# A change to a kernel

A Trainium2 kernel in Tile. Each change is traced through the code before it is run; then its result is given, and at the end why.

## The inputs

From the reference program:

~~~python
D_MODEL = 1024
BATCH = 1
SEQ = 256
DEPTH = 1
N_MIXERS = 3
N_MEM = 256
MIX_WIDTH = (3 * D_MODEL) // 4
XATTN_HEADS = 4
XATTN_WIDTH = D_MODEL - MIX_WIDTH
XATTN_HEAD_DIM = XATTN_WIDTH // XATTN_HEADS
CAT_WIDTH = MIX_WIDTH + XATTN_WIDTH
S5_GROUP = 16
S5_GROUPS = MIX_WIDTH // S5_GROUP
S5_STATE = 64
S5_DT_MIN = 1e-3
S5_DT_MAX = 1e-1
S5_IN = MIX_WIDTH
ML_HEADS = 4
ML_QK = MIX_WIDTH // 2
ML_DQK = ML_QK // ML_HEADS
ML_DV = MIX_WIDTH // ML_HEADS
ML_CONV = 4
ML_CHUNK = 64
ML_IN = 2 * ML_QK + 2 * MIX_WIDTH + 2 * ML_HEADS
RET_HEADS = 4
RET_QK = MIX_WIDTH // 2
RET_DQK = RET_QK // RET_HEADS
RET_DV = MIX_WIDTH // RET_HEADS
RET_CHUNK = 128
RET_IN = 2 * RET_QK + 2 * MIX_WIDTH
ROPE_BASE = 10000.0
N_EXPERTS = 32
TOP_K = 4
D_EXPERT = D_MODEL
SWIGLU_LIMIT = 7.0
SWIGLU_ALPHA = 1.702
MOE_BLOCK = 256
DEEPNORM_ALPHA = (2.0 * DEPTH) ** 0.25
DEEPNORM_BETA = (8.0 * DEPTH) ** -0.25
LN_EPS = 1e-5
kernel_name = 'hybrid_s5_mlstm_retention_moe_deepnorm'
~~~

The reference program's inputs, by name, type and shape:

~~~text
x: float32 [1, 256, 1024]
mem: float32 [1, 256, 1024]
positions: int32 [1, 256]
mem_w_k: float32 [1024, 256]
mem_w_v: float32 [1024, 256]
l0_w_in: float32 [1024, 1024]
l0_s5_a_re: float32 [48, 64]
l0_s5_a_im: float32 [48, 64]
l0_s5_log_dt: float32 [48]
l0_s5_b_re: float32 [48, 64, 16]
l0_s5_b_im: float32 [48, 64, 16]
l0_s5_c_re: float32 [48, 16, 64]
l0_s5_c_im: float32 [48, 16, 64]
l0_s5_d: float32 [768]
l0_s5_w_glu: float32 [768, 768]
l0_s5_b_glu: float32 [768]
l1_w_in: float32 [1024, 2568]
l1_ml_conv_q: float32 [4, 384]
l1_ml_conv_k: float32 [4, 384]
l1_ml_b_i: float32 [4]
l1_ml_b_f: float32 [4]
l1_ml_norm_g: float32 [768]
l2_w_in: float32 [1024, 2560]
l2_ret_norm_g: float32 [768]
l3_w_in: float32 [1024, 1024]
l3_s5_a_re: float32 [48, 64]
l3_s5_a_im: float32 [48, 64]
l3_s5_log_dt: float32 [48]
l3_s5_b_re: float32 [48, 64, 16]
l3_s5_b_im: float32 [48, 64, 16]
l3_s5_c_re: float32 [48, 16, 64]
l3_s5_c_im: float32 [48, 16, 64]
l3_s5_d: float32 [768]
l3_s5_w_glu: float32 [768, 768]
l3_s5_b_glu: float32 [768]
w_out: float32 [1, 1024, 1024]
ln1_g: float32 [1, 1024]
ln1_b: float32 [1, 1024]
ln2_g: float32 [1, 1024]
ln2_b: float32 [1, 1024]
router_w: float32 [1, 1024, 32]
router_b: float32 [1, 32]
exp_w_gu: float32 [1, 32, 1024, 2048]
exp_b_gu: float32 [1, 32, 2048]
exp_w_down: float32 [1, 32, 1024, 1024]
exp_b_down: float32 [1, 32, 1024]
~~~

## The kernel

This version passes the check below. Parts that the changes do not touch are left out, as marked.

~~~python
import math
from contextlib import ExitStack
import concourse.bass as bass
import concourse.tile as tile
from concourse import mybir
from concourse.masks import make_identity
from concourse._compat import with_exitstack
F32 = mybir.dt.float32
I32 = mybir.dt.int32
U32 = mybir.dt.uint32
AF = mybir.ActivationFunctionType
ALU = mybir.AluOpType
AX = mybir.AxisListType
P = 128
D = 1024
NT = 256
KT = D // P
MIX = 768
NG, NS, NH = 48, 64, 16
Q, NC = 8, 32
NE = 32
CAP = 64
ALPHA = 2.0 ** 0.25
LN_EPS = 1e-5
MISS = 8192.0
ROWS = 2
NBIG = 22
# ... lines 28 to 33 left out
RND = 12582912.0
# ... lines 35 to 66 left out
):
    nc = tc.nc
    V, S, PE, G, SP = nc.vector, nc.scalar, nc.tensor, nc.gpsimd, nc.sync
    keep = ctx.enter_context(tc.tile_pool(name="keep", bufs=1))
    big = ctx.enter_context(tc.tile_pool(name="big", bufs=1)).tile([P, NBIG * 2048], F32, tag="big", name="big")
    psum = ctx.enter_context(tc.tile_pool(name="psum", bufs=8, space=bass.MemoryType.PSUM))
    dram = ctx.enter_context(tc.tile_pool(name="dram", bufs=1, space=bass.MemoryType.DRAM))
    pre = ExitStack()
    prep = pre.enter_context(tc.tile_pool(name="pre", bufs=1))
# ... lines 76 to 83 left out
    def big_tile(name):
        k = slot_of[name]
        return big[:, 2048 * k : 2048 * (k + 1)]
    ring = [2 * k + n for k in (0, 1, 2, 3, 4, 6, 8, 7, 9, 5) for n in range(0, 2, ROWS)]
    def next_block():
        ring.append(ring.pop(0))
        return big[:, 2048 * ring[-1] : 2048 * (ring[-1] + ROWS)]
    def bank(name):
        return psum.tile([P, 512], F32, tag="ps", name=name)
    def small(name, shape=(P, NG), dt=F32):
        return prep.tile(list(shape), dt, tag=name, name=name)
    def keep_t(name, shape, dt=F32):
        return keep.tile(list(shape), dt, tag=name, name=name)
    last_of = {}
    def pin(ins):
        key = (ins.ins.engine, id(nc.cur_bb.bb))
        if key in last_of:
            tc.add_manual_dep(
                ins.ins, last_of[key],
                mybir.DependencyInfo(mybir.DependencyClass.NoSync, mybir.DependencyReason.DATA), reason="order",
            )
        last_of[key] = ins.ins.name
        return ins
    class Ordered:
        def __init__(self, eng):
            self.eng = eng
        def __getattr__(self, name):
            f = getattr(self.eng, name)
            return lambda *a, **k: pin(f(*a, **k))
    S = Ordered(S)
    V = Ordered(V)
    SP = Ordered(SP)
    def mm(o, lhsT, rhs, start, stop, shared=False):
        pin(PE.matmul(o, lhsT, rhs, start=start, stop=stop, skip_group_check=shared))
    def tr(o, in_, idn=None):
        pin(PE.transpose(o, in_, ident if idn is None else idn))
    def tt(o, x0, x1, op, eng=None):
        return (eng or V).tensor_tensor(out=o, in0=x0, in1=x1, op=op)
    def ts(o, x0, s1, op0, s2=None, op1=ALU.bypass, eng=None):
        return (eng or V).tensor_scalar(out=o, in0=x0, scalar1=s1, scalar2=s2, op0=op0, op1=op1)
    def stt(o, x0, s, x1, op0, op1):
        return V.scalar_tensor_tensor(out=o, in0=x0, scalar=s, in1=x1, op0=op0, op1=op1)
    ones = keep_t("ones", (P, P))
    V.memset(ones, 1.0)
    ident = keep_t("ident", (P, P))
    make_identity(nc, ident)
    def busy(n):
        ps = bank("busy") if n else None
        for _ in range(n):
            mm(ps[:, 0:P], ones, ones, True, True)
# ... lines 134 to 151 left out
        rows = w_in[2 * k2 * P : (2 * k2 + 2) * P, :].rearrange("(k p) n -> p k n", p=P)
# ... lines 153 to 180 left out
    same = small("same", (P, NH))
# ... lines 182 to 197 left out
    for hf, eng in ((0, V.tensor_copy), (1, S.copy)):
# ... lines 199 to 212 left out
        def take():
            t = big_tile(name)
            pad.append(t[:, 0 : 768 + NH])
            o = [t[:, 784 * k : 784 * k + 768].rearrange("p (g h) -> p g h", h=NH) for k in range(2)]
            for h8, ps in enumerate(banks):
                v = ps[:, 0 : 8 * NG].rearrange("p (h g) -> p g h", h=8)
                hs = slice(8 * h8, 8 * h8 + 8)
                a_of(o[0][:, :, hs], v)
                for q in range(2):
                    pq, pr = slice(64 * q, 64 * q + 64), slice(64 - 64 * q, P - 64 * q)
                    b_of(o[1][pq, :, hs], v[pr], pq)
            return o
        return take
    dbg("@xT", None)
    def transposed(name, src):
        t = big_tile(name).rearrange("p (k n) -> p k n", k=KT)
        for i in range(2):
            for k4 in range(2):
                ps = bank(f"{name}{i}{k4}")
                for k in range(4):
                    kt = 4 * k4 + k
                    tr(ps[:, P * k : P * k + P], src[:, i, kt * P : (kt + 1) * P])
                S.copy(t[:, 4 * k4 : 4 * k4 + 4, i * P : (i + 1) * P], ps.rearrange("p (k n) -> p k n", k=4))
        return t
# ... lines 237 to 240 left out
    def project(k0, k1):
        for kt in range(k0, k1):
            for q in range(6):
                mm(
                    ups[q // 2][:, NT * (q % 2) : NT * (q % 2) + NT], win[kt][:, P * q : P * q + P], xT[:, kt, :],
                    kt == 0 and q % 2 == 0, kt == KT - 1, True,
                )
# ... lines 248 to 273 left out
    def together(*chains):
        chains = list(chains)
        while chains:
            chains = [c for c in chains if next(c, chains) is not chains]
    dt, mag, tmp = small("dt"), small("mag"), small("tmp")
    den, num, co_re, co_im = small("den"), small("num"), small("co_re"), small("co_im")
    def denominator():
        yield tt(den, lam_re, lam_re, ALU.mult)
        yield tt(tmp, lam_im, lam_im, ALU.mult)
        yield tt(den, den, tmp, ALU.add)
        yield V.reciprocal(den, den)
    together(dve_exp(dt, par[:, 2, :], "ea"), denominator())
    ang, kf, r1, r2, sgn = small("ang"), small("kf"), small("r1"), small("r2"), small("sgn")
    sn, cs, kh, dl = small("sn"), small("cs"), small("kh"), small("dl")
    def series(o, coef, last):
        yield ts(o, r2, coef[-1], ALU.mult)
        for ck in coef[-2:0:-1]:
            yield stt(o, o, ck, r2, ALU.add, ALU.mult)
        yield stt(o, o, coef[0], last, ALU.add, ALU.mult)
# ... lines 293 to 303 left out
        for _ in range(6):
# ... lines 305 to 311 left out
    def sign():
        for _ in range(3):
            yield
        yield ts(kh, kf, 0.5, ALU.mult, RND, ALU.add)
        yield ts(kh, kh, RND, ALU.subtract, -2.0, ALU.mult)
        yield tt(kh, kh, kf, ALU.add)
        yield tt(kh, kh, kh, ALU.mult)
        yield ts(sgn, kh, -2.0, ALU.mult, 1.0, ALU.add)
    def magnitude():
        yield tt(dl, dt, lam_re, ALU.mult)
        yield from dve_exp(mag, dl, "eb")
    together(angle(), sign(), magnitude())
    def cmul(o_re, o_im, x_re, x_im, y_re, y_im, t1, t2):
        tt(t1, x_re, y_re, ALU.mult)
        tt(t2, x_im, y_im, ALU.mult)
        tt(o_re, t1, t2, ALU.subtract)
        tt(t1, x_re, y_im, ALU.mult)
        tt(t2, x_im, y_re, ALU.mult)
        tt(o_im, t1, t2, ALU.add)
# ... lines 331 to 354 left out
        for o, src in ((cv[pa, 0], cs), (cv[pa, 1], sn), (mv_[pa], mag)):
            G.tensor_copy(o, src[pa].rearrange("p (r a) -> p a r", a=2)[:, a])
    for _ in range(3):
# ... lines 358 to 383 left out
    ud = dram.tile([MIX, NT], F32, tag="ud", name="ud")
    SP.dma_start(ud.rearrange("(q p) n -> p q n", p=P), ut.rearrange("p q s c -> p q (s c)"))
    dbg("@M1A", None)
    ptmp = [big_tile(f"ptmp{k}") for k in range(2)]
    def power(name, j, k0, m, pt, eng=G):
        gs = slice(16 * j, 16 * j + 16)
        o = big_tile(name)
        for dst, mat, tb in ((o, m[0], tab[0]), (ptmp[pt], m[1], tab[1])):
            tt(
                dst.rearrange("p (g k h) -> p g k h", g=16, k=Q),
                mat[:, gs, :].unsqueeze(2).to_broadcast([P, 16, Q, NH]),
                tb[:, gs, k0 : k0 + Q].unsqueeze(3).to_broadcast([P, 16, Q, NH]), ALU.mult,
            )
        if eng is not None:
            tt(o, o, ptmp[pt], ALU.add, eng)
        return o
    def groups(ts_):
        return [t[:, P * g : P * g + P] for t in ts_ for g in range(16)]
# ... lines 402 to 406 left out
    def load_wo(k2):
        t = big_tile(f"wo{k2}").rearrange("p (k n) -> p k n", k=2)
        if k2 == 3:
            SP.dma_start(t, w_out[0, MIX:D, :].rearrange("(k p) n -> p k n", p=P))
        elif k2 < 2:
            SP.dma_start(t, ov[0:P, 2 * k2 : 2 * k2 + 2, :])
        else:
            op = ov[P:192].rearrange("r (q e) n -> e r q n", e=2)
            for e in range(2):
                SP.dma_start(t[64 * e : 64 * e + 64], op[e])
        return [t[:, 0, :], t[:, 1, :]]
# ... lines 418 to 433 left out
    def proj(name, o, lhs_of, rhs_of, qs=(0, 1)):
        ps = bank(f"{name}{qs[0]}")
        for q in qs:
            for kt in range(KT):
                mm(ps[:, NT * q : NT * q + NT], lhs_of(q, kt), rhs_of(q, kt), kt == 0, kt == KT - 1)
        S.copy(o[:, qs[0] : qs[-1] + 1], ps.rearrange("p (q n) -> p q n", q=2)[:, qs[0] : qs[-1] + 1])
# ... lines 440 to 443 left out
    def load_wgl(k2):
        t = big_tile(f"wgl{k2}")[:, 0:1536].rearrange("p (k n) -> p k n", k=2)
        if k2 < 2:
            SP.dma_start(t, gv[0:P, 2 * k2 : 2 * k2 + 2, :])
        else:
            gp = gv[P:192].rearrange("r (q e) n -> e r q n", e=2)
            for e in range(2):
                SP.dma_start(t[64 * e : 64 * e + 64], gp[e])
        return [t[:, 0, :], t[:, 1, :]]
# ... lines 453 to 459 left out
        ps = bank(f"kb{b}")
# ... lines 461 to 479 left out
    def cmul4(o_re, o_im, x_re, x_im, y_re, y_im, t):
        yield tt(t[0], x_re, y_re, ALU.mult)
        yield tt(t[1], x_im, y_im, ALU.mult)
        yield tt(t[2], x_re, y_im, ALU.mult)
        yield tt(t[3], x_im, y_re, ALU.mult)
        yield tt(o_re, t[0], t[1], ALU.subtract)
        yield tt(o_im, t[2], t[3], ALU.add)
    def sq(o, i_):
        return cmul4(o[:, 0], o[:, 1], i_[:, 0], i_[:, 1], i_[:, 0], i_[:, 1], s4)
# ... lines 489 to 510 left out
    for b in range(3):
        for a in range(2):
            ps = bank(f"kc{b}{a}")
            for l in range(4):
                tr(ps[:, P * l : P * l + P], kr[:, 4 * b + l, NH - NH * a : NH - NH * a + P])
            S.copy(tv[b][:, :, Q - 1 - a, :], ps.rearrange("p (g h) -> p g h", h=2 * NH)[:, :, 0:NH])
    def shifted(b):
        for m, rows in ((1, ((32, 64), (64, 96), (96, 128))), (2, ((64, 128),)), (3, ((96, 128),))):
            for r0, r1 in rows:
                S.copy(
                    tv[b][r0:r1, :, Q - 2 - 2 * m : Q - 2 * m, :],
                    tv[b][r0 - 32 * m : r1 - 32 * m, :, Q - 2 : Q, :],
                )
    tj = [tz[(g % 12) // 4][:, P * (4 * (g % 4) + g // 12) :][:, 0:P] for g in range(NG)]
    shifted(0)
    dbg("@KM1", None)
    proj("kps", kT, lambda q, kt: wk[:, kt, P * q : P * q + P], lambda q, kt: memT[:, kt, :], (1,))
    dbg("@LG1", None)
    wgl += load_wgl(1)
    dbg("@SM", None)
    scores = []
    for i in range(2):
        sc = [bank(f"sc{i}{e}") for e in range(2)]
        for h2 in range(2):
            for e in range(2):
                pe = slice(64 * e, 64 * e + 64)
                mm(
                    sc[e][:, NT * h2 : NT * h2 + NT], xqT[pe, h2, i * P : (i + 1) * P], kT[pe, h2, :],
                    True, True, True,
                )
        scores.append(sc)
# ... lines 542 to 556 left out
    def m1_turned(j):
        t = m1p_t[j]
        for g4 in range(4):
            ps = bank(f"m1tp{j}{g4}")
            for n in range(4):
                tr(ps[:, P * n : P * n + P], t[:, P * (4 * g4 + n) : P * (4 * g4 + n) + P])
            S.copy(t[:, 512 * g4 : 512 * g4 + 512], ps)
        return [t[:, P * g : P * g + P] for g in range(16)]
    m1t = m1_turned(0)
# ... lines 566 to 571 left out
    for r2 in range(3):
        ps = bank(f"sip{r2}")
        for rr in range(2):
            for a in range(2):
                for j in range(4):
                    gl = 2 * (2 * r2 + rr) + a
                    mm(
                        ps[32 * j : 32 * j + 32, 256 * rr : 256 * rr + 256]
                        .rearrange("p (q a s) -> p a q s", q=2, a=2)[:, a],
                        u_sb[:, 12 * j + gl, :], m1t[12 * j + gl].rearrange("p (q s) -> p q s", q=2),
                        rr == 0 and a == 0, True, True,
                    )
        S.copy(s_in[:, 2 * r2 : 2 * r2 + 2, :], ps.rearrange("p (l n) -> p l n", l=2))
    svt = big_tile("sv")
    sv = [svt[:, 768 * q : 768 * q + 768] for q in range(2)]
    for q in range(2):
        dst = sv[q].rearrange("p (j l c) -> p l j c", j=4, l=6)
        for l0, l1 in ((0, 4), (4, 6)):
            ps = bank(f"stp{q}{l0}")
            for n in range(l1 - l0):
                tr(ps[:, P * n : P * n + P], s_in[:, l0 + n, P * q : P * q + P])
            S.copy(dst[:, l0:l1], ps[:, 0 : P * (l1 - l0)].rearrange("p (l j c) -> p l j c", j=4, c=NC))
    for i, sc in enumerate(scores):
        mx, sm = sums[i]
        for hd in range(4):
            S.activation(
                prob[:, i, hd, :], sc[hd % 2][:, NT * (hd // 2) : NT * (hd // 2) + NT], AF.Exp,
                bias=mx[:, hd : hd + 1], scale=0.125, accum_out=sm[:, hd : hd + 1],
            )
    dbg("@VM", None)
    proj("vmp", vm, lambda q, kt: memT[:, kt, P * q : P * q + P], lambda q, kt: wv[:, kt, :], (0,))
    shifted(2)
    dbg("@VM1", None)
    proj("vmp", vm, lambda q, kt: memT[:, kt, P * q : P * q + P], lambda q, kt: wv[:, kt, :], (1,))
    dbg("@SC1", None)
    s_re, s_im = sv
    g_re, g_im = gt[:, 0:768], gt[:, 768:1536]
    tw = big_tile("tw")
    ta, tb = tw[:, 0:768], tw[:, 768:1536]
    r8f = r8.rearrange("p r c -> p (r c)")
    def rotated(o, x0, x1, op):
        tt(ta, x0, w_re, ALU.mult)
        tt(tb, x1, w_im, ALU.mult)
        tt(ta, ta, tb, op)
        V.tensor_tensor_scan(out=o, data0=r8f, data1=ta, initial=0.0, op0=ALU.mult, op1=ALU.add)
    rotated(g_re, s_re, s_im, ALU.add)
    dbg("@SMr", None)
    for i, (_, sm) in enumerate(sums):
        V.reciprocal(sm, sm)
        for hd in range(4):
            S.mul(prob[:, i, hd, :], prob[:, i, hd, :], sm[:, hd : hd + 1])
    rotated(g_im, s_im, s_re, ALU.subtract)
    dbg("@LG2", None)
    wgl += load_wgl(2)
# ... lines 626 to 633 left out
    def y_out(gl, j):
        return yb[gl // 4][32 * j : 32 * j + 32, P * (gl % 4) : P * (gl % 4) + P]
    for gl in range(12):
        for j in range(4):
            mm(
                y_out(gl, j).rearrange("p (t h) -> p t h", h=NH), u_sb[:, 12 * j + gl, :], tj[12 * j + gl].rearrange("p (t h) -> p t h", h=NH),
                gl % 4 == 0, False, True,
            )
    dbg("@PV1", None)
    pT = big_tile("pT").rearrange("p (m h n) -> p m h n", m=2, h=4)
    for i in range(2):
        for m in range(2):
            ps = bank(f"pTp{i}{m}")
            for hd in range(4):
                tr(ps[:, P * hd : P * hd + P], prob[:, i, hd, m * P : (m + 1) * P])
            S.copy(pT[:, m, :, i * P : (i + 1) * P], ps.rearrange("p (h n) -> p h n", h=4))
    pv = bank("pv")
    for h2 in range(2):
        for m in range(2):
            for e in range(2):
                hd = 2 * h2 + e
                mm(
                    pv[64 * e : 64 * e + 64, NT * h2 : NT * h2 + NT], vm[:, m, 64 * hd : 64 * hd + 64],
                    pT[:, m, hd, :], m == 0 and h2 == 0, m == 1, True,
                )
    S.copy(ymem, pv.rearrange("p (q n) -> p q n", q=2))
    dbg("@LX", None)
    x2 = big_tile("x2").rearrange("p (i d) -> p i d", i=2)
# ... lines 662 to 664 left out
    gb = big_tile("gb").rearrange("p (r n) -> p r n", r=2)
    for r, src in enumerate((ln1_g, ln1_b)):
        SP.dma_start(gb[:, r, :], src.rearrange("o n -> (o n)").partition_broadcast(P))
    dbg("@SC2", None)
    xs = big_tile("xs")[:, 0:1536].rearrange("p (g c) -> p g c", c=NC)
    G.memset(xs[:, :, 0], 0.0)
    xv = xs.rearrange("p (r a) c -> p a r c", a=2)
    def most(t):
        return t.rearrange("p (r c) -> p r c", c=NC)[:, :, 0 : NC - 1]
    for q, y0, y1, op in ((0, w_re, w_im, ALU.subtract), (1, w_im, w_re, ALU.add)):
        tt(most(ta), most(g_re), most(y0), ALU.mult)
        tt(most(tb), most(g_im), most(y1), ALU.mult)
        for a in range(2):
            pa = slice(64 * a, 64 * a + 64)
            tt(xv[64 * q : 64 * q + 64, a, :, 1:NC], most(ta)[pa], most(tb)[pa], op)
    dbg("@Om1", None)
    yp = [[bank(f"yp{i}{hf}") for hf in range(2)] for i in range(2)]
    cat = [ymem[:, 0, :], ymem[:, 1, :]]
    def out_mem(i):
        for hf in range(2):
            for q in range(2):
                mm(yp[i][hf], cat[q][:, i * P : (i + 1) * P], wo[q][:, 512 * hf : 512 * hf + 512], q == 0, False)
    dbg("@Yx", None)
    for gl in range(12):
        for j in range(4):
            mm(
                y_out(gl, j), xs[:, 12 * j + gl, :], m2[12 * j + gl],
                False, True, True,
            )
    out_mem(1)
# ... lines 695 to 706 left out
    for t4 in range(2):
        ts_ = slice(4 * t4, 4 * t4 + 4)
        ps = bank(f"yTa{t4}")
        for t in range(4):
            tr(ps[:, P * t : P * t + P], yg[:, 4 * t4 + t, 0:8, :].rearrange("p g h -> p (g h)"))
        (S.copy if t4 else V.tensor_copy)(yT_v[:, ts_, 0:4, :], ps.rearrange("p (t q c) -> p t q c", t=4, q=4))
    for t4 in range(2):
        ts_ = slice(4 * t4, 4 * t4 + 4)
        ps = bank(f"yTb{t4}")
        for t in range(4):
            tr(ps[0:64, P * t : P * t + P], yg[:, 4 * t4 + t, 8:12, :].rearrange("p g h -> p (g h)"))
        for e, eng in ((0, V.tensor_copy), (1, S.copy)):
            eng(
                yT_v[64 * e : 64 * e + 64, ts_, 4:6, :],
                ps[0:64, :].rearrange("p (t q e c) -> p e t q c", t=4, q=2, e=2)[:, e],
            )
    out_mem(0)
    bgp = bank("bgp")
    tr(bgp[:, 0:6], bg6, ident[0:6, 0:6])
    bglu = small("bglu", (P, 6))
    V.tensor_copy(bglu, bgp[:, 0:6])
    tr(bgp[:, 8:24], gl16, ident[0:16, 0:16])
    gcol, wg, rb2 = small("gcol", (P, 16)), keep_t("wg", (P, KT, NE)), keep_t("rb2", (1, NE))
    V.tensor_copy(gcol, bgp[:, 8:24])
    tt(wg, wr, gcol[:, 0:KT].unsqueeze(2).to_broadcast([P, KT, NE]), ALU.mult, G)
    rbp = bank("rbp")
    for kt in range(KT):
        mm(rbp[0:1, 0:NE], gcol[:, KT + kt : KT + kt + 1], wr[:, kt, :], kt == 0, False)
    mm(rbp[0:1, 0:NE], ones[0:1, 0:1], rb, False, True)
    V.tensor_copy(rb2, rbp[0:1, 0:NE])
    ymT = big_tile("ymT")[:, 0:1536].rearrange("p (q n) -> p q n", q=6)
    for mq in range(6):
        ps = bank(f"zp{mq}")
        for kq in range(6):
            if mq < 4:
                mm(ps[:, 0:NT], wgl[kq][:, 192 * mq : 192 * mq + P], yT[:, kq, :], kq == 0, kq == 5)
                continue
            for e in range(2):
                c0 = 192 * (2 * (mq - 4) + e) + P
                mm(ps[64 * e : 64 * e + 64, 0:NT], wgl[kq][:, c0 : c0 + 64], yT[:, kq, :], kq == 0, kq == 5, True)
        S.activation(sgm[:, mq % 2, :], ps[:, 0:NT], AF.Sigmoid, bias=bglu[:, mq : mq + 1], scale=1.0)
        tt(ymT[:, mq, :], yT[:, mq, :], sgm[:, mq % 2, :], ALU.mult)
    dbg("ymT", ymT)
    dbg("@OUT", None)
    def norm_stats(half, hf, n):
        st = keep_t(f"st{n}", (P, 2, 6)) if hf == 0 else norm_of[n]
        norm_of[n] = st
        V.bn_stats(st[:, hf, :], half)
    norm_of = {}
    mhalf = keep_t("mhalf", (P, 1))
    G.memset(mhalf, -0.5)
    def norm_of_stats(n):
        mv = keep_t(f"mv{n}", (P, 2))
        yv = keep_t(f"yv{n}", (P, 1))
        V.bn_aggr(mv, norm_of[n])
        ts(yv, mv[:, 1:2], LN_EPS, ALU.add)
        tt(yv, yv, mhalf, ALU.pow, G)
        return mv[:, 0:1], yv
    iota_i, iota_j = small("iota_i", (P, CAP), I32), small("iota_j", (P, NE), I32)
    iota64 = keep_t("iota64", (P, CAP))
    G.iota(iota_i, pattern=[[1, CAP]], base=-int(MISS), channel_multiplier=0)
    G.tensor_copy(iota64, iota_i)
    iota32 = keep_t("iota32", (P, NE))
    G.iota(iota_j, pattern=[[1, NE]], base=0, channel_multiplier=0)
# ... lines 771 to 775 left out
    h_sb = big_tile("h_sb").rearrange("p (i d) -> p i d", i=2)
    def affine(i, hf, eng):
        hs = slice(512 * hf, 512 * hf + 512)
        tt(h_sb[:, i, hs], x2[:, i, hs], gb[:, 0, hs], ALU.mult, eng)
        tt(h_sb[:, i, hs], h_sb[:, i, hs], gb[:, 1, hs], ALU.add, eng)
    cat += [ymT[:, q, :] for q in range(6)]
    QO = 4
    def out_q(i, hf, qs):
        for q in qs:
            mm(yp[i][hf], cat[q][:, i * P : (i + 1) * P], wo[q][:, 512 * hf : 512 * hf + 512], False, q == 7)
    for q in range(2, QO):
        for i in range(2):
            for hf in range(2):
                out_q(i, hf, (q,))
    for i in range(2):
        for hf in range(2):
            hs = slice(512 * hf, 512 * hf + 512)
            out_q(i, hf, range(QO, 8))
            stt(x2[:, i, hs], x2[:, i, hs], ALPHA, yp[i][hf], ALU.mult, ALU.add)
            norm_stats(x2[:, i, hs], hf, f"{i}")
        mean, rs = norm_of_stats(f"{i}")
        for hf in range(2):
            hs = slice(512 * hf, 512 * hf + 512)
            ts(x2[:, i, hs], x2[:, i, hs], mean, ALU.subtract, rs, ALU.mult)
        affine(i, 0, G)
        if i == 0:
# ... lines 802 to 806 left out
    work = ctx.enter_context(tc.tile_pool(name="work", bufs=2))
    def wt(shape, tag, name, dt=F32):
        n = 2 if tag in ("ogT", "y") else 1
        return work.tile(list(shape), dt, tag=tag, name=f"{tag}_{name}", bufs=n)
    hT = [wt((P, KT, P), "y", f"hT{i}") for i in range(2)]
    lgts = wt((P, 512), "xl", "lgts")
    og4 = wt((P, 512), "xr", "og4").rearrange("p (q i k e) -> p q i k e", q=2, i=2, e=NE)
    oh4, og4 = og4[:, 0], og4[:, 1]
    msk, gate, rk = (keep_t(n, (P, 2, NE)) for n in ("msk", "gate", "rk"))
    def logits(i):
        for k4 in range(2):
            ps = bank(f"hTp{i}{k4}")
            for k in range(4):
                kt = 4 * k4 + k
                tr(ps[:, P * k : P * k + P], x2[:, i, kt * P : (kt + 1) * P])
            S.copy(hT[i][:, 4 * k4 : 4 * k4 + 4, :], ps.rearrange("p (k n) -> p k n", k=4))
        ps = bank(f"lgp{i}")
        mm(ps[0:NE, 0:P], rb2, ones[0:1, :], True, False)
        for kt in range(KT):
            mm(ps[0:NE, 0:P], wg[:, kt, :], hT[i][:, kt, :], False, kt == KT - 1)
        lgt = lgts[0:NE, P * i : P * i + P]
        S.copy(lgt, ps[0:NE, 0:P])
        return lgt
    def logits_t(i, lgt):
        ps = bank(f"lgq{i}")
        tr(ps[:, 0:NE], lgt, ident[0:NE, 0:NE])
        return ps[:, 0:NE]
    def chosen(i, lgp):
        V.tensor_copy(lg[:, i, :], lgp)
        V.max(out=m8[:, i, :], in_=lg[:, i, :])
        V.max_index(out=ix[:, i, :], in_max=m8[:, i, :], in_values=lg[:, i, :])
        V.tensor_copy(ixf[:, i, :], ix[:, i, 0:4])
        tt(
            oh4[:, i], iota32.unsqueeze(1).to_broadcast([P, 4, NE]), ixf[:, i].unsqueeze(2).to_broadcast([P, 4, NE]),
            ALU.is_equal,
        )
        V.tensor_reduce(out=msk[:, i, :], in_=oh4[:, i].rearrange("p k e -> p e k"), axis=AX.X, op=ALU.add)
    def ranks(i, ps):
        stt(rk[:, i, :], msk[:, i, :], -MISS, ps, ALU.mult, ALU.add)
    def up_bias(n, sel):
        ps = [bank(f"gu{b}_{n}") for b in range(2)]
        for hf in range(2):
            for b in range(2):
                mm(
                    ps[b][64 * hf : 64 * hf + 64, :], sel[b],
                    bgu[NE * b : NE * b + NE, 512 * hf : 512 * hf + 512], True, False, True,
                )
        return ps
    def sel_of(e):
        return [ident[NE * b : NE * b + NE, NE * b + e : NE * b + e + 1].to_broadcast([NE, CAP]) for b in range(2)]
    lg0 = logits(0)
    ps = up_bias("e0", sel_of(0))
    lg0 = logits_t(0, lg0)
    lg1 = logits(1)
    chosen(0, lg0)
    affine(1, 1, V)
    rkp0, rkp1 = bank("rkp0"), bank("rkp1")
    mm(rkp0[:, 0:NE], lower, msk[:, 0, :], True, True)
    ranks(0, rkp0[:, 0:NE])
    busy(2)
    lg1 = logits_t(1, lg1)
    mm(rkp1[:, 0:NE], ones, msk[:, 0, :], True, False, True)
    dbg("@experts", None)
    hv = h_sb.rearrange("p i (t r j) -> p i t j r", r=P, j=ROWS)
    def gather(n, xg, ranks, base, between=lambda: None):
        w = CAP * len(ranks)
        oh = wt((P, 2, 2 * CAP), "oh", n)
        ps = [bank(f"xgp{k}_{n}") for k in range(len(ranks))]
        for i in range(2):
            if i:
                between()
            for k, rank in enumerate(ranks):
                ts(oh[:, i, CAP * k : CAP * k + CAP], base, rank[i], ALU.is_equal)
            for kt in range(KT):
                c = w * kt % 512
                mm(
                    ps[w * kt // 512][:, c : c + w], hv[:, i, kt // ROWS, kt % ROWS], oh[:, i, 0:w],
                    c == 0 and i == 0, i == 1, True,
                )
        k = 512 // w
        for n_, p in enumerate(ps):
            S.copy(xg[:, k * n_ : k * n_ + k, :], p.rearrange("p (k c) -> p k c", k=k))
    def slot_gates(og, rank, gt, base):
        for i in range(2):
            ts(og[:, i, :], base, rank[i], ALU.is_equal, gt[i], ALU.mult)
    def gates_t(n, og, k):
        ps = bank(f"ogp_{n}")
        for i in range(2):
            tr(ps[0:k, P * i : P * i + P], og[:, i, 0:k])
        ogT = wt((P, 2, P), "ogT", n)
        S.copy(ogT[0:k], ps[0:k, 0:NT].rearrange("p (i t) -> p i t", i=2))
        return ogT
    def up(ps, xg, w_of, between=lambda kt: None):
        for kt in range(KT):
            w = w_of(kt)
            between(kt)
            for b in range(2):
                for hf in range(2):
                    mm(
                        ps[b][64 * hf : 64 * hf + 64, :], xg[:, kt, :],
                        w[:, D * b + 512 * hf : D * b + 512 * hf + 512], False, kt == KT - 1, True,
                    )
    def act(n, ps):
        xl_, xr = wt((P, 512), "xl", n), wt((P, 512), "xr", n)
        sg = ps[0]
        V.tensor_scalar(out=xl_, in0=ps[0], scalar1=7.0, scalar2=None, op0=ALU.min)
        S.activation(sg, xl_, AF.Sigmoid, scale=1.702)
        V.tensor_scalar(out=xr, in0=ps[1], scalar1=7.0, scalar2=-7.0, op0=ALU.min, op1=ALU.max)
        V.scalar_tensor_tensor(out=xr, in0=xr, scalar=1.0, in1=xl_, op0=ALU.add, op1=ALU.mult)
        V.tensor_tensor(out=xr, in0=xr, in1=sg, op=ALU.mult)
        return xr
    def act_t(n, a):
        ps = bank(f"atp_{n}")
        av = a.rearrange("s (c p j) -> s c j p", p=P, j=2 * ROWS)
        for c in range(4):
            tr(ps[:, P * c : P * c + P], av[:, c // (2 * ROWS), c % (2 * ROWS)])
        at = wt((P, 512), "xl", f"t{n}")
        S.copy(at, ps)
        at = at.rearrange("p (c s) -> p c s", c=4)
        return at
    def down(n, at, w_of, y):
        ps = [bank(f"dn_{n}")] * 2
        if n == f"e{NE - 1}":
            ps[1] = bank(f"dn1_{n}")
        for kk in range(KT):
            w = w_of(kk)
            for dh in range(2):
                mm(
                    ps[dh][64 * dh : 64 * dh + 64, :], at[:, kk % 4, 64 * (kk // 4) : 64 * (kk // 4) + 64],
                    w[:, 512 * dh : 512 * dh + 512], kk == 0, kk == KT - 1, True,
                )
        for dh, eng in ((0, V.tensor_copy), (1, S.copy)):
            eng(y[:, 512 * dh : 512 * dh + 512], ps[dh][64 * dh : 64 * dh + 64, :])
    acc = None
    def combine(n, y, ogT, late=None):
        nonlocal acc
        first = acc is None
        if first:
            acc = big_tile("acc").rearrange("p (i d) -> p i d", i=2)
        for i in range(2):
            for dh in range(2):
                ps = bank(f"cb{i}{dh}_{n}")
                ds_ = slice(512 * dh, 512 * dh + 512)
                mm(ps, ogT[:, i, :], y[:, ds_], True, late is None)
                if late is not None:
                    mm(ps, late[:, D + P * i : D + P * i + P], late[:, ds_], False, True)
                if first:
                    a = stt(acc[:, i, ds_], h_sb[:, i, ds_], ALPHA, ps, ALU.mult, ALU.add)
                else:
                    a = tt(acc[:, i, ds_], acc[:, i, ds_], ps, ALU.add)
                last_of["acc"] = a.ins.name
    def load_gu(src):
        w = []
        for t in range(KT // ROWS):
            b = next_block().rearrange("p (j n) -> p j n", j=ROWS)
            SP.dma_start(b, src[t * ROWS * P : (t + 1) * ROWS * P, :].rearrange("(p j) n -> p j n", j=ROWS))
            w += [b[:, j, :] for j in range(ROWS)]
        return w
    def load_down(src, split=False):
        n, w = 2 * ROWS, []
        for t in range(KT // n):
            b = next_block().rearrange("p (j n) -> p j n", j=n)
            rows = src[t * n * P : (t + 1) * n * P, :].rearrange("(p j) n -> p j n", j=n)
            if split and t == KT // n - 1:
                for js in ((slice(0, n - 2), slice(n - 2, n - 1), slice(n - 1, n)) if n > 2 else (slice(0, 1), slice(1, 2))):
                    SP.dma_start(b[:, js], rows[:, js])
            else:
                SP.dma_start(b, rows)
            w += [b[:, j, :] for j in range(n)]
        return w
    def ranks_of(e):
        return [rk[:, i, e : e + 1] for i in range(2)]
    def slot_gates_of(e):
        slot_gates(
            og[:, :, CAP * (e % 2) : CAP * (e % 2) + CAP], [rk[:, i, e : e + 1] for i in range(2)],
            [gate[:, i, e : e + 1] for i in range(2)], iota64,
        )
    def rest_of_ranks():
        chosen(1, lg1)
        mm(rkp1[:, 0:NE], lower, msk[:, 1, :], False, True, True)
        ranks(1, rkp1[:, 0:NE])
        busy(3)
    xgs = wt((P, KT, 2 * CAP), "xg", "e0")
    gather("e0", xgs[:, :, 0:CAP], [ranks_of(0)], iota64, rest_of_ranks)
    V = nc.vector
    for i in range(2):
        tt(ex[:, i, :], m8[:, i, 0:4], m8[:, i, 0:1].to_broadcast([P, 4]), ALU.subtract)
        S.activation(ex[:, i, :], ex[:, i, :], AF.Exp, accum_out=sm2[:, i : i + 1])
    V.reciprocal(sm2, sm2)
    tt(ex, ex, sm2.unsqueeze(2).to_broadcast([P, 2, 4]), ALU.mult)
    tt(og4, oh4, ex.unsqueeze(3).to_broadcast([P, 2, 4, NE]), ALU.mult)
    for i in range(2):
        V.tensor_reduce(out=gate[:, i, :], in_=og4[:, i].rearrange("p k e -> p e k"), axis=AX.X, op=ALU.add)
    og = wt((P, 2, 2 * CAP), "og", "e0")
    slot_gates_of(0)
    cnt_f = keep_t("cnt_f", (1, 1))
    dbg("rk", rk)
    dbg("gate", gate)
    def padded(n, width, rows):
        t = big_tile(n)
        G.memset(t[:, 0:width], 0.0)
        for r, src in rows:
            SP.dma_start(t[r, 0:D], src)
        return t
    def load_gb2(n):
        return padded("rows2", D, ((slice(0, 1), ln2_g), (slice(1, 2), ln2_b)))
    def spread_gb2(n, rows2):
        gb2 = big_tile("gb2").rearrange("p (r n) -> p r n", r=2)
        for r in range(2):
            for hf in range(2):
                hs = slice(512 * hf, 512 * hf + 512)
                bc = bank(f"bc{r}{hf}_{n}")
                mm(bc, ident[:, r : r + 1].to_broadcast([P, P]), rows2[:, hs], True, True)
                S.copy(gb2[:, r, hs], bc)
        return gb2
    def gates_e(late):
        ps = bank("gTp")
        for i in range(2):
            tr(ps[0:NE, P * i : P * i + P], gate[:, i, :])
        S.copy(late[0:NE, D : D + NT], ps[0:NE, 0:NT])
    def finish(n, src, gb2, early):
        nonlocal V, G
        V, G = Ordered(nc.vector), Ordered(nc.gpsimd)
        halves = [slice(512 * hf, 512 * hf + 512) for hf in range(2)]
        o = big_tile("o").rearrange("p (i d) -> p i d", i=2)
        mean, rs, nb = [None] * 2, [None] * 2, [keep_t(f"nb{i}", (P, 1)) for i in range(2)]
        def first(i):
            stt(o[:, i, halves[0]], src[i][0], mean[i], gb2[:, 0, halves[0]], ALU.subtract, ALU.mult)
        def second(i):
            stt(o[:, i, halves[0]], o[:, i, halves[0]], rs[i], gb2[:, 1, halves[0]], ALU.mult, ALU.add)
            S.dma_start(out[0, i * P : (i + 1) * P, halves[0]], o[:, i, halves[0]])
        def shift(i):
            stt(nb[i], mean[i], -1.0, rs[i], ALU.mult, ALU.mult)
            S.activation(o[:, i, halves[1]], src[i][1], AF.Identity, bias=nb[i], scale=rs[i])
        def other(i, eng):
            for r, op in ((0, ALU.mult), (1, ALU.add)):
                tt(o[:, i, halves[1]], o[:, i, halves[1]], gb2[:, r, halves[1]], op, eng)
            SP.dma_start(out[0, i * P : (i + 1) * P, halves[1]], o[:, i, halves[1]])
        for i in range(2):
            for hf in range(2):
                early(i, hf)
                if i and hf:
                    shift(0)
                    first(0)
                norm_stats(src[i][hf], hf, f"{i}")
            mean[i], rs[i] = norm_of_stats(f"{i}")
        other(0, G)
        first(1)
        second(0)
        shift(1)
        second(1)
        other(1, V)
        V, G = nc.vector, nc.gpsimd
    def preload(i, hf):
        mm(accp[i][hf], ident, acc[:, i, 512 * hf : 512 * hf + 512], True, False)
    y = last = None
    for e in range(NE):
        if e == NE - 14:
            k = ring[0]
            slot_of.update(bd=k, gb2=k, rows2=k + 1, o=k + 1)
            del ring[0 : 2 // ROWS]
            late = padded("bd", D + NT, ((slice(0, NE), b_down[0]),))
            rows2 = load_gb2("e")
        gu = load_gu(w_gu[0, e])
        dn = load_down(w_down[0, e], e == NE - 1)
        if e == NE - 1:
            cnt = wt((1, 1), "cnt", "cnt", I32)
            tc.add_manual_dep(
                V.tensor_copy(cnt, cnt_f).ins, last_of["acc"],
                mybir.DependencyInfo(mybir.DependencyClass.NoSync, mybir.DependencyReason.DATA), reason="order",
            )
            fullest = nc.values_load(cnt, min_val=0, max_val=NT)
        if e == NE - 1:
            accp = [[bank(f"accp{i}{hf}") for hf in range(2)] for i in range(2)]
        up(ps, xgs[:, :, CAP * (e % 2) : CAP * (e % 2) + CAP], lambda kt: gu[kt], lambda kt: preload(1, kt - 5) if e == NE - 1 and kt in (5, 6) else None)
        if e == 0:
            for i in range(2):
                mm(rkp0[0:1, NE : 2 * NE], ones[:, 0:1], msk[:, i, :], i == 0, i == 1, True)
            V.tensor_reduce(out=cnt_f, in_=rkp0[0:1, NE : 2 * NE], axis=AX.X, op=ALU.max)
        if e == NE - 12:
            gates_e(late)
        if e == NE - 8:
            gb2 = spread_gb2("e", rows2)
        if e == NE - 1:
            for hf in range(2):
                preload(0, hf)
        a = act(f"e{e}", ps)
        if e % 2 == 0:
            y = wt((P, D), "y", f"e{e}")
        if last is not None:
            combine(*last, late if e == NE - 12 else None)
            last = None
        if e + 1 < NE:
            if e % 2:
                ogT = gates_t(f"e{e}", og, P)
                og = wt((P, 2, 2 * CAP), "og", f"e{e + 1}")
                xgs = wt((P, KT, 2 * CAP), "xg", f"e{e + 1}")
                gather(f"e{e + 1}", xgs, [ranks_of(e + 1), ranks_of(e + 2)], iota64)
                slot_gates_of(e + 1)
                slot_gates_of(e + 2)
            elif e == 0:
                gather("e1", xgs[:, :, CAP : 2 * CAP], [ranks_of(1)], iota64)
                slot_gates_of(1)
        elif e % 2:
            ogT = gates_t(f"e{e}", og, P)
        at = act_t(f"e{e}", a)
        if e + 1 < NE:
            ps = up_bias(f"e{e + 1}", sel_of(e + 1))
        down(f"e{e}", at, lambda kk: dn[kk], y[64 * (e % 2) : 64 * (e % 2) + 64, :])
        if e % 2:
            last = (f"e{e}", y, ogT)
    _, y, ogT = last
    finish(
        "e", accp, gb2,
        lambda i, hf: mm(accp[i][hf], ogT[:, i, :], y[:, 512 * hf : 512 * hf + 512], False, True),
    )
    for i in range(2):
        for hf in range(2):
            S.copy(acc[:, i, 512 * hf : 512 * hf + 512], accp[i][hf])
    with tc.If(fullest > CAP):
        ecur, pidx = keep_t("ecur", (P, 1)), keep_t("pidx", (P, 1))
        pidx_i, tidx = keep_t("pidx_i", (P, 1), I32), keep_t("tidx", (P, 1), I32)
        G.iota(pidx_i, pattern=[[0, 1]], base=0, channel_multiplier=1)
        V.tensor_scalar(out=tidx, in0=pidx_i, scalar1=31, scalar2=None, op0=ALU.bitwise_and)
        V.tensor_copy(pidx, tidx)
        V.memset(ecur, 0.0)
        with tc.For_i(0, NE, 1) as e:
            eoh, esel = wt((P, NE), "eoh", "f"), wt((P, 1), "esel", "f")
            V.tensor_scalar(out=eoh, in0=iota32, scalar1=ecur, scalar2=None, op0=ALU.is_equal)
            V.tensor_tensor(out=esel, in0=pidx, in1=ecur, op=ALU.is_equal)
            er, eg, et = wt((P, 2), "er", "f"), wt((P, 2), "eg", "f"), wt((P, 2, NE), "et", "f")
            eb = eoh.unsqueeze(1).to_broadcast([P, 2, NE])
            V.tensor_tensor(out=et, in0=rk, in1=eb, op=ALU.mult)
            V.tensor_reduce(out=er, in_=et, axis=AX.X, op=ALU.add)
            V.tensor_tensor(out=et, in0=gate, in1=eb, op=ALU.mult)
            V.tensor_reduce(out=eg, in_=et, axis=AX.X, op=ALU.add)
            sel = [esel[NE * b : NE * b + NE, :].to_broadcast([NE, CAP]) for b in range(2)]
            for rnd in range(1, NT // CAP):
                base = wt((P, CAP), "base", f"b{rnd}")
                ts(base, iota64, float(CAP * rnd), ALU.add)
                og = wt((P, 2, 2 * CAP), "og", f"f{rnd}")
                erank = [er[:, i : i + 1] for i in range(2)]
                xg = wt((P, KT, 2 * CAP), "xg", f"f{rnd}")[:, :, 0:CAP]
                gather(f"f{rnd}", xg, [erank], base)
                slot_gates(og[:, :, 0:CAP], erank, [eg[:, i : i + 1] for i in range(2)], base)
                ogT = gates_t(f"f{rnd}", og, CAP)
                gsrc = w_gu[0, bass.ds(e, 1)].rearrange("o k n -> (o k) n")
                dsrc = w_down[0, bass.ds(e, 1)].rearrange("o k n -> (o k) n")
                ps = up_bias(f"f{rnd}", sel)
                gu = load_gu(gsrc)
                up(ps, xg, lambda kt: gu[kt])
                a = act(f"f{rnd}", ps)
                dn = load_down(dsrc)
                y = wt((P, D), "y", f"f{rnd}")
                down(f"f{rnd}", act_t(f"f{rnd}", a), lambda kk: dn[kk], y[0:CAP, :])
                combine(f"f{rnd}", y[0:CAP, :], ogT[0:CAP])
            V.tensor_scalar(out=ecur, in0=ecur, scalar1=1.0, scalar2=None, op0=ALU.add)
    with tc.If(fullest > CAP):
        gb2 = spread_gb2("f", load_gb2("f"))
        finish(
            "f", [[acc[:, i, 512 * hf : 512 * hf + 512] for hf in range(2)] for i in range(2)], gb2,
            lambda i, hf: None,
        )
_INS = [
# ... lines 1171 to 1174 left out
_OUTS = [((1, 256, 1024), 'float32')]
def kernel(**inputs):
# ... lines 1177 to 1180 left out
    from concourse.bass_utils import run_bass_kernel_spmd as _run
    nc = _bacc.Bacc("TRN2", target_bir_lowering=False, num_devices=1)
    arrays, args = {}, []
    for name in _INS:
        a = _np.ascontiguousarray(inputs[name])
        arrays[f"in_{name}_dram"] = a
        args.append(nc.dram_tensor(f"in_{name}_dram", a.shape, _mybir.dt.from_np(a.dtype), kind="ExternalInput").ap())
    for i, (shape, dtype) in enumerate(_OUTS):
        dt = _mybir.dt.from_np(_np.dtype(dtype))
        args.append(nc.dram_tensor(f"out_{i}_dram", shape, dt, kind="ExternalOutput").ap())
# ... lines 1191 to 1196 left out
~~~

## The check

Each version is built for the chip and then run in the instruction-level simulator with its race detector on. The run must end, and the outputs must be finite and agree with the reference within bounds. A version can fail by a data race, a semaphore race, a deadlock, NaN or inf, wrong values, a read of memory that it has not written, or a refusal by the build. The simulator fills memory that was never written with NaN and refuses most reads of bytes that still belong to an earlier tile. Tile gives a tile its slot at its first write; tiles of one tag take their slots in the order in which the code first writes them, while other ready work may be reordered; a deadlock over slots is found when the kernel is built.

## Change 1, to the kernel above

~~~diff
--- before.py
+++ after.py
@@ -843,8 +843,8 @@
         V.tensor_reduce(out=msk[:, i, :], in_=oh4[:, i].rearrange("p k e -> p e k"), axis=AX.X, op=ALU.add)
     def ranks(i, ps):
         stt(rk[:, i, :], msk[:, i, :], -MISS, ps, ALU.mult, ALU.add)
-    def up_bias(n, sel):
-        ps = [bank(f"gu{b}_{n}") for b in range(2)]
+    def up_bias(n, sel, ps=None):
+        ps = [bank(f"gu{b}_{n}") for b in range(2)] if ps is None else ps
         for hf in range(2):
             for b in range(2):
                 mm(
@@ -889,8 +889,8 @@
     def slot_gates(og, rank, gt, base):
         for i in range(2):
             ts(og[:, i, :], base, rank[i], ALU.is_equal, gt[i], ALU.mult)
-    def gates_t(n, og, k):
-        ps = bank(f"ogp_{n}")
+    def gates_t(n, og, k, ps=None):
+        ps = bank(f"ogp_{n}") if ps is None else ps
         for i in range(2):
             tr(ps[0:k, P * i : P * i + P], og[:, i, 0:k])
         ogT = wt((P, 2, P), "ogT", n)
@@ -915,19 +915,17 @@
         V.scalar_tensor_tensor(out=xr, in0=xr, scalar=1.0, in1=xl_, op0=ALU.add, op1=ALU.mult)
         V.tensor_tensor(out=xr, in0=xr, in1=sg, op=ALU.mult)
         return xr
-    def act_t(n, a):
-        ps = bank(f"atp_{n}")
+    def act_t(n, a, ps=None, at=None):
+        ps = bank(f"atp_{n}") if ps is None else ps
         av = a.rearrange("s (c p j) -> s c j p", p=P, j=2 * ROWS)
         for c in range(4):
             tr(ps[:, P * c : P * c + P], av[:, c // (2 * ROWS), c % (2 * ROWS)])
-        at = wt((P, 512), "xl", f"t{n}")
+        at = wt((P, 512), "xl", f"t{n}") if at is None else at
         S.copy(at, ps)
         at = at.rearrange("p (c s) -> p c s", c=4)
         return at
-    def down(n, at, w_of, y):
-        ps = [bank(f"dn_{n}")] * 2
-        if n == f"e{NE - 1}":
-            ps[1] = bank(f"dn1_{n}")
+    def down(n, at, w_of, y, ps=None):
+        ps = [bank(f"dn_{n}")] * 2 if ps is None else ps
         for kk in range(KT):
             w = w_of(kk)
             for dh in range(2):
@@ -967,11 +965,9 @@
         for t in range(KT // n):
             b = next_block().rearrange("p (j n) -> p j n", j=n)
             rows = src[t * n * P : (t + 1) * n * P, :].rearrange("(p j) n -> p j n", j=n)
-            if split and t == KT // n - 1:
-                for js in ((slice(0, n - 2), slice(n - 2, n - 1), slice(n - 1, n)) if n > 2 else (slice(0, 1), slice(1, 2))):
-                    SP.dma_start(b[:, js], rows[:, js])
-            else:
-                SP.dma_start(b, rows)
+            cuts = (0, n) if not split else (0, 2, n) if t == 0 else (0, 2, n - 1, n)
+            for j0, j1 in zip(cuts, cuts[1:]):
+                SP.dma_start(b[:, j0:j1], rows[:, j0:j1])
             w += [b[:, j, :] for j in range(n)]
         return w
     def ranks_of(e):
@@ -1030,32 +1026,31 @@
         halves = [slice(512 * hf, 512 * hf + 512) for hf in range(2)]
         o = big_tile("o").rearrange("p (i d) -> p i d", i=2)
         mean, rs, nb = [None] * 2, [None] * 2, [keep_t(f"nb{i}", (P, 1)) for i in range(2)]
-        def first(i):
-            stt(o[:, i, halves[0]], src[i][0], mean[i], gb2[:, 0, halves[0]], ALU.subtract, ALU.mult)
-        def second(i):
-            stt(o[:, i, halves[0]], o[:, i, halves[0]], rs[i], gb2[:, 1, halves[0]], ALU.mult, ALU.add)
-            S.dma_start(out[0, i * P : (i + 1) * P, halves[0]], o[:, i, halves[0]])
-        def shift(i):
-            stt(nb[i], mean[i], -1.0, rs[i], ALU.mult, ALU.mult)
-            S.activation(o[:, i, halves[1]], src[i][1], AF.Identity, bias=nb[i], scale=rs[i])
-        def other(i, eng):
-            for r, op in ((0, ALU.mult), (1, ALU.add)):
-                tt(o[:, i, halves[1]], o[:, i, halves[1]], gb2[:, r, halves[1]], op, eng)
-            SP.dma_start(out[0, i * P : (i + 1) * P, halves[1]], o[:, i, halves[1]])
+        def first(i, hf):
+            stt(o[:, i, halves[hf]], src[i][hf], mean[i], gb2[:, 0, halves[hf]], ALU.subtract, ALU.mult)
+        def second(i, hf, eng):
+            stt(o[:, i, halves[hf]], o[:, i, halves[hf]], rs[i], gb2[:, 1, halves[hf]], ALU.mult, ALU.add)
+            eng.dma_start(out[0, i * P : (i + 1) * P, halves[hf]], o[:, i, halves[hf]])
         for i in range(2):
             for hf in range(2):
                 early(i, hf)
-                if i and hf:
-                    shift(0)
-                    first(0)
-                norm_stats(src[i][hf], hf, f"{i}")
-            mean[i], rs[i] = norm_of_stats(f"{i}")
-        other(0, G)
-        first(1)
-        second(0)
-        shift(1)
-        second(1)
-        other(1, V)
+        for hf in range(2):
+            norm_stats(src[0][hf], hf, "0")
+        mean[0], rs[0] = norm_of_stats("0")
+        norm_stats(src[1][0], 0, "1")
+        stt(nb[0], mean[0], -1.0, rs[0], ALU.mult, ALU.mult)
+        S.activation(o[:, 0, halves[1]], src[0][1], AF.Identity, bias=nb[0], scale=rs[0])
+        norm_stats(src[1][1], 1, "1")
+        mean[1], rs[1] = norm_of_stats("1")
+        for r, op in ((0, ALU.mult), (1, ALU.add)):
+            tt(o[:, 0, halves[1]], o[:, 0, halves[1]], gb2[:, r, halves[1]], op, G)
+        first(0, 0)
+        second(0, 0, SP)
+        first(1, 0)
+        second(1, 0, S)
+        first(1, 1)
+        second(1, 1, SP)
+        S.dma_start(out[0, 0:P, halves[1]], o[:, 0, halves[1]])
         V, G = nc.vector, nc.gpsimd
     def preload(i, hf):
         mm(accp[i][hf], ident, acc[:, i, 512 * hf : 512 * hf + 512], True, False)
@@ -1067,7 +1062,9 @@
             del ring[0 : 2 // ROWS]
             late = padded("bd", D + NT, ((slice(0, NE), b_down[0]),))
             rows2 = load_gb2("e")
-        gu = load_gu(w_gu[0, e])
+        gu = load_gu(w_gu[0, e]) if e < NE - 1 else gu_last
+        if e == NE - 2:
+            gu_last = load_gu(w_gu[0, e + 1])
         dn = load_down(w_down[0, e], e == NE - 1)
         if e == NE - 1:
             cnt = wt((1, 1), "cnt", "cnt", I32)
@@ -1076,9 +1073,8 @@
                 mybir.DependencyInfo(mybir.DependencyClass.NoSync, mybir.DependencyReason.DATA), reason="order",
             )
             fullest = nc.values_load(cnt, min_val=0, max_val=NT)
-        if e == NE - 1:
-            accp = [[bank(f"accp{i}{hf}") for hf in range(2)] for i in range(2)]
-        up(ps, xgs[:, :, CAP * (e % 2) : CAP * (e % 2) + CAP], lambda kt: gu[kt], lambda kt: preload(1, kt - 5) if e == NE - 1 and kt in (5, 6) else None)
+        if e < NE - 1:
+            up(ps, xgs[:, :, CAP * (e % 2) : CAP * (e % 2) + CAP], lambda kt: gu[kt])
         if e == 0:
             for i in range(2):
                 mm(rkp0[0:1, NE : 2 * NE], ones[:, 0:1], msk[:, i, :], i == 0, i == 1, True)
@@ -1087,43 +1083,56 @@
             gates_e(late)
         if e == NE - 8:
             gb2 = spread_gb2("e", rows2)
+        if e == NE - 2:
+            accp = [[bank(f"accp{i}{hf}") for hf in range(2)] for i in range(2)]
+            a = act(f"e{e}", ps)
+            y = wt((P, D), "y", f"e{e}")
+            for i in range(2):
+                for hf in range(2):
+                    ds_ = slice(512 * hf, 512 * hf + 512)
+                    mm(accp[i][hf], ident, acc[:, i, ds_], True, False)
+                    mm(accp[i][hf], last[2][:, i, :], last[1][:, ds_], False, False)
+            tb = [bank(f"tail{k}") for k in range(4)]
+            at = act_t(f"e{e}", a, tb[0], big_tile("bd")[:, 1536:2048])
+            ps = up_bias(f"e{e + 1}", sel_of(e + 1), tb[1:3])
+            up(ps, xgs[:, :, CAP : 2 * CAP], lambda kt: gu_last[kt])
+            a = act(f"e{e + 1}", ps)
+            ogT = gates_t(f"e{e}", og, P, tb[3])
+            down(f"e{e}", at, lambda kk: dn[kk], y[0:64, :], [tb[0]] * 2)
+            continue
         if e == NE - 1:
-            for hf in range(2):
-                preload(0, hf)
+            at = act_t(f"e{e}", a, tb[3])
+            down(f"e{e}", at, lambda kk: dn[kk], y[64:P, :], tb[1:3])
+            break
         a = act(f"e{e}", ps)
         if e % 2 == 0:
             y = wt((P, D), "y", f"e{e}")
         if last is not None:
             combine(*last, late if e == NE - 12 else None)
             last = None
-        if e + 1 < NE:
-            if e % 2:
-                ogT = gates_t(f"e{e}", og, P)
-                og = wt((P, 2, 2 * CAP), "og", f"e{e + 1}")
-                xgs = wt((P, KT, 2 * CAP), "xg", f"e{e + 1}")
-                gather(f"e{e + 1}", xgs, [ranks_of(e + 1), ranks_of(e + 2)], iota64)
-                slot_gates_of(e + 1)
-                slot_gates_of(e + 2)
-            elif e == 0:
-                gather("e1", xgs[:, :, CAP : 2 * CAP], [ranks_of(1)], iota64)
-                slot_gates_of(1)
-        elif e % 2:
+        if e % 2:
             ogT = gates_t(f"e{e}", og, P)
+            og = wt((P, 2, 2 * CAP), "og", f"e{e + 1}")
+            xgs = wt((P, KT, 2 * CAP), "xg", f"e{e + 1}")
+            gather(f"e{e + 1}", xgs, [ranks_of(e + 1), ranks_of(e + 2)], iota64)
+            slot_gates_of(e + 1)
+            slot_gates_of(e + 2)
+        elif e == 0:
+            gather("e1", xgs[:, :, CAP : 2 * CAP], [ranks_of(1)], iota64)
+            slot_gates_of(1)
         at = act_t(f"e{e}", a)
-        if e + 1 < NE:
-            ps = up_bias(f"e{e + 1}", sel_of(e + 1))
+        ps = up_bias(f"e{e + 1}", sel_of(e + 1))
         down(f"e{e}", at, lambda kk: dn[kk], y[64 * (e % 2) : 64 * (e % 2) + 64, :])
         if e % 2:
             last = (f"e{e}", y, ogT)
-    _, y, ogT = last
     finish(
         "e", accp, gb2,
         lambda i, hf: mm(accp[i][hf], ogT[:, i, :], y[:, 512 * hf : 512 * hf + 512], False, True),
     )
-    for i in range(2):
-        for hf in range(2):
-            S.copy(acc[:, i, 512 * hf : 512 * hf + 512], accp[i][hf])
     with tc.If(fullest > CAP):
+        for i in range(2):
+            for hf in range(2):
+                S.copy(acc[:, i, 512 * hf : 512 * hf + 512], accp[i][hf])
         ecur, pidx = keep_t("ecur", (P, 1)), keep_t("pidx", (P, 1))
         pidx_i, tidx = keep_t("pidx_i", (P, 1), I32), keep_t("tidx", (P, 1), I32)
         G.iota(pidx_i, pattern=[[0, 1]], base=0, channel_multiplier=1)
~~~

### Trace

1. The hunks, in order.
   - `up_bias`, `gates_t`, `act_t` and `down` accept caller-supplied PSUM banks. `act_t` also accepts a caller-supplied SBUF target `at`.
   - `load_down` with `split` cuts both blocks into smaller DMAs.
   - `finish` is reordered: all four `early` matmuls come first, then statistics, then the affine steps, with output DMAs on SP and S.
   - The weight loads change: at e=30, `gu_last = load_gu(w_gu[0, 31])` is inserted between `load_gu` of 30 and `load_down` of 30.
   - `accp` moves to e=30. The tail uses banks `tb[0..3]` and the SBUF columns `big_tile("bd")[:, 1536:2048]`. Iteration 30 ends with `continue` and 31 with `break`.
   - The `acc` copies move into the `If`.

2. `load_down` split. With ROWS=2, n=4. For t=0 the cuts are (0,2,4), and for t=1 they are (0,2,3,4). Every j in 0..3 is loaded once. Without split the cuts are (0,4), the same single DMA as before. Nothing is lost here.

3. Ring of weight blocks. `ring` holds one entry for each of ten k values, since `range(0, 2, 2)` gives only n=0, so there are 10 blocks of two slots. At e = NE-14 = 18, `del ring[0 : 2 // ROWS]` removes one, leaving 9. `load_gu` takes KT//ROWS = 4 blocks and `load_down` takes KT//4 = 2.
   - First trip (e=0): 6 of 10 blocks. Middle trip (e=20): 6 of 9. In these trips the loads of one expert do not overlap each other.
   - Trip e=30: name the blocks b0..b8 from the front of the ring. `gu` of 30 takes b0,b1,b2,b3. `gu_last` takes b4..b7. `dn` takes b8 and then the tenth request, which wraps to b0.

4. Is b0 still needed when the second `dn` block is loaded? `gu[0]` and `gu[1]` are views of b0. They are read by `up(ps, xgs[...], lambda kt: gu[kt])`, which the code issues after `dn = load_down(...)`. `big` is one tile and the views are plain column ranges, so no slot release guards them. Dependencies follow the traced order: the DMA of w_down[30] rows 512..1023 into b0 comes after the DMA of w_gu[30] rows 0..255, and `up` comes after both. The matmuls for kt=0 and kt=1 therefore multiply expert 30's hidden input by down weights in place of gate/up weights. All bytes are written and ordered, so neither NaN nor a race follows, only a wrong activation for expert 30.

5. Do the loads of e=31 add to this? `gu = gu_last` there, and `load_down` takes b1,b2, which are `gu` of 30 kt 2..5. By then `up` of 30 has been issued in the code, so the writes wait on it. `gu_last` in b4..b7 survives, and `dn` of 30 in b8,b0 is read before iteration 31. That part holds.

6. The new SBUF target. `slot_of.update(bd=k, gb2=k, rows2=k + 1, o=k + 1)` puts `bd` and `gb2` in the same slot. `padded("bd", D + NT, ...)` uses only columns 0..1279, which makes 1536..2047 look free. Is it free at e=30? At e = NE-8 = 24, `gb2 = spread_gb2("e", rows2)` writes `big_tile("gb2").rearrange("p (r n) -> p r n", r=2)`, which is 2 x 1024 = 2048 columns, the whole slot. Columns 1536..2047 are `gb2[:, 1, 512:1024]`, the second half of ln2_b.

7. Following that write: `act_t` at e=30 does `S.copy(at, ps)` into those 512 columns. Nothing spreads gb2 again before `finish("e", accp, gb2, ...)`. There, `tt(o[:, 0, halves[1]], ..., gb2[:, 1, halves[1]], ALU.add, G)` and `second(1, 1, SP)` add this range. Each token p gets expert 30's transposed activations in place of the bias over output columns 512..1023, for both token tiles. The values are finite and initialised. They are SwiGLU activations of a normalised input, not rounding-sized numbers.

8. PSUM slots at e=30. Live before: the two `gu*_e30` banks and `dn_e29`. `accp` adds four (7), and `tb[0]` makes eight. `tb[1]` and `tb[2]` wait for releases. `act` of 30 and the copies of `dn_e29` are issued earlier and need none of the new banks, so they finish and free three. `tb[3]` takes the last. First writes go accp, tb0, tb1, tb2, tb3, in code order. No cycle appears.

9. Bank reuse. `tb[0]` carries the transposes, is copied out to `at`, then takes `down` of 30 in partitions 0..63 and 64..127. The start flag clears per bank x quadrant as the Trainium skill's PSUM page states, and the two halves occupy different quadrants. `tb[1:3]` hold gate/up of 31; their `act` reads are complete before `down` of 31 depends on `at`. `tb[3]` holds the gates, then the transposes of 31, after the copy to `ogT`. Each `accp` bank has only its own accumulation group: start, add of expert pair 29, final add in `early`.

10. Work tiles. `xr` and `xl` have one buffer. `xr` of 30 is read by the transposes issued before `act` of 31. `xl` of 30 is last read inside its own `act`, and passing `at` keeps `xl` free. `y` and `ogT` have two each: pair 28/29 and pair 30/31. `og` and `xgs` for 30 and 31 were filled at e=29. No slot deadlock follows.

11. `finish`. For i=0, half 1, `nb` and ACT Identity give (x-mean)*rs before G multiplies and adds in SBUF, legal for that engine. The DVE calls read one PSUM tensor plus SBUF. `o` in slot k+1 overwrites `rows2`, last read at e=24. `second(1, 1, SP)` and the final S DMA cover the remaining output quarters. The moved `acc` copies sit inside the `If`, where `acc` is first needed again. `fullest` is still set at e=31 before `break`.

12. Weighing. Two faults are certain on every schedule, since both follow traced order: expert 30's first gate/up block is replaced by down weights, and the second half of the ln2 bias is replaced by activations. Both produce finite, ordered, initialised data. No build refusal, slot cycle or unordered access was found to precede them. The second touches every token in half of the output columns. The forecast is a mismatch against the reference.

Verdict before the run: it gives wrong values (chance of passing: 3 in 100).

### Result

The version deadlocked.

~~~text
DeadlockException: Deadlock detected!
Tile xgp0_f1_4755 (needed by I-4727, BassTileLoopBlock from kernel.py::1142) is waiting for a slot of tag 'ps' of pool 'psum' (bufs=8); only 4 of that tag's slots are held (by accp00_4539, accp01_4540, accp10_4541, accp11_4542), but this control-flow block can't start until as many are free as its body uses.
If the tiles on a line above must be live at the same time, raise bufs= for their tag or give some of them another tag.
  line 1200, in kernel: with _tile.TileContext(nc) as tc:
~~~

## Trying a fix

`xgp0_f1_4755` is the first bank that `gather` asks for in the fallback loop, I-4727. That block starts only when as many `ps` slots are free as its body uses; `accp00_4539` to `accp11_4542` hold four of 8. The change moved `S.copy(acc[...], accp[i][hf])` inside `with tc.If(fullest > CAP):`, so the last readers of those banks sit in the block that encloses the waiting loop. The banks must be read out before the `If`; the copies go back there. Two further faults stand in the trace. Step 4: the tenth block request reloads b0 before `up` reads it, so expert 30's down load must follow that `up`. Steps 6 and 7: `at` overwrites `gb2`; slot `o` is idle from e=24 until `finish`.

~~~diff
--- before.py
+++ after.py
@@ -1066,5 +1066,6 @@
         if e == NE - 2:
             gu_last = load_gu(w_gu[0, e + 1])
-        dn = load_down(w_down[0, e], e == NE - 1)
+        if e != NE - 2:
+            dn = load_down(w_down[0, e], e == NE - 1)
         if e == NE - 1:
             cnt = wt((1, 1), "cnt", "cnt", I32)
@@ -1076,4 +1077,6 @@
         if e < NE - 1:
             up(ps, xgs[:, :, CAP * (e % 2) : CAP * (e % 2) + CAP], lambda kt: gu[kt])
+        if e == NE - 2:
+            dn = load_down(w_down[0, e])
         if e == 0:
             for i in range(2):
@@ -1094,5 +1097,5 @@
                     mm(accp[i][hf], last[2][:, i, :], last[1][:, ds_], False, False)
             tb = [bank(f"tail{k}") for k in range(4)]
-            at = act_t(f"e{e}", a, tb[0], big_tile("bd")[:, 1536:2048])
+            at = act_t(f"e{e}", a, tb[0], big_tile("o")[:, 1536:2048])
             ps = up_bias(f"e{e + 1}", sel_of(e + 1), tb[1:3])
             up(ps, xgs[:, :, CAP : 2 * CAP], lambda kt: gu_last[kt])
@@ -1130,8 +1133,8 @@
         lambda i, hf: mm(accp[i][hf], ogT[:, i, :], y[:, 512 * hf : 512 * hf + 512], False, True),
     )
+    for i in range(2):
+        for hf in range(2):
+            S.copy(acc[:, i, 512 * hf : 512 * hf + 512], accp[i][hf])
     with tc.If(fullest > CAP):
-        for i in range(2):
-            for hf in range(2):
-                S.copy(acc[:, i, 512 * hf : 512 * hf + 512], accp[i][hf])
         ecur, pidx = keep_t("ecur", (P, 1)), keep_t("pidx", (P, 1))
         pidx_i, tidx = keep_t("pidx_i", (P, 1), I32), keep_t("tidx", (P, 1), I32)
~~~

With the copies outside, all four `accp` banks can be released before the control-flow block, as in the passing kernel. Expert 30 reads b0 before its second down block lands there, and the load order on SP stays the same. `at` in slot `o` is read by `down` of 30 before `finish` writes that slot. The new wait of the b0 load on `up` closes no cycle. What remains is a fault in the reordered tail that the deadlock hid; a pass is likely. Chance of passing: 87 in 100.

The patched version passed the check.

The run confirms the three mends together; no run tested one alone, and the patched version was not run on a chip. The deadlock is cured. Given up: the `acc` copies made only in the fallback, and the early request for expert 30's down blocks, now traced after its `up`. In change 1 the copies already stood before the loop in the code, but inside the same `If`, and the four banks still counted as held. Copies in an earlier `If` of their own were not tried.

## Why change 1 failed

A tile's release depends on all its accessors, and an `If` is scheduled as one unit. Before the change the copies, the last accesses of `accp`, preceded that unit and so protected the loop.

The message gives the reservation rule. One round of the loop body writes ten `ps` tiles: one `xgp`, one `ogp`, two `gu`, one `atp`, one `dn` and four `cb`. Three rounds make 30 in a tag of 8 slots, so the body likely asks for all of them.

On a chip. The build stops while the instructions are being ordered, so no program exists and nothing reaches a chip.

The trace in hindsight. Step 11 left the gap: "The moved `acc` copies sit inside the `If`, where `acc` is first needed again." That is true of `acc`, but the step did not ask how long the copies keep `accp` held. Step 8 counted `ps` slots only at e=30; no step counted them at the `For_i`. Step 12 inherited the gap and forecast a mismatch, while the build stopped first. The printed code has `bufs=8`, four `accp` banks whose last reader had moved into the block, and a loop body that asks for ten banks a round; the exact reservation rule comes from the message.

The two faults of steps 4 and 7 hold on recount: ten block requests against a ring of nine, and columns 1536..2047 of the slot that `gb2` fills. Their effect was never run, since the build stopped first. The patched version has neither.

To carry over. When the last access of a pool tile that was first written outside moves into a `tc.If` or loop block, count that tile as held at any control-flow block nested there, and compare the slots left with those the nested body uses.
